# A change to a kernel

A Trainium2 kernel in raw Bass. Each change is traced through the code before it is run; then its result is given, and at the end why.

## The inputs

From the reference program:

~~~python
D_MODEL = 1024
BATCH = 1
SEQ = 256
DEPTH = 2
N_A_LAYERS = DEPTH // 2
N_B_LAYERS = DEPTH - N_A_LAYERS
RMS_EPS = 1e-6
RET_HEADS = D_MODEL // 256
RET_QK_DIM = D_MODEL // RET_HEADS
RET_V_DIM = 2 * D_MODEL // RET_HEADS
RET_IN_WIDTH = 6 * D_MODEL
RET_CHUNK = 128
RET_ROT_BASE = 10000.0
GN_EPS = 1e-6
ATT_HEADS = 16
ATT_HEAD_DIM = D_MODEL // ATT_HEADS
DIL_GROUPS = ((128, 1), (512, 4), (2048, 16))
N_GROUPS = 3
ATT_BLOCK = 128
ROPE_THETA = 500000.0
ROPE_DIMS = ATT_HEAD_DIM // 4
Q_WIDTH = N_GROUPS * ATT_HEADS * ATT_HEAD_DIM
D_FF = 2816
CONV_WIDTH = 3
MEM_LEN = 256
EPS = 1e-6
GLA_HEADS = 4
GLA_DV = 96
GLA_DK = 48
GLA_QK = GLA_HEADS * GLA_DK
GLA_WIDTH = GLA_HEADS * GLA_DV
GLA_GATE_RANK = 16
GLA_TAU = 16.0
GLA_CHUNK = 64
CONV_WIDTH_2 = 256
CONV_K = 3
MLA_HEADS = 6
MLA_NOPE = 64
MLA_ROPE = 32
MLA_V = 64
MLA_Q_RANK = 256
MLA_KV_RANK = 256
MLA_WIDTH = MLA_HEADS * MLA_V
ROPE_BASE = 10000.0
Q_BLOCK = 128
D_MIX = GLA_WIDTH + CONV_WIDTH_2 + MLA_WIDTH
def setup_inputs(seed=0):
    out = dict(first_inputs(seed))
    for name, value in second_inputs(seed + 1).items():
        if name != "x":
            out[name + "_2"] = value
    return out
def setup_inputs(seed=0):
    import zlib
    import numpy as np
    out = dict(_drawn_inputs(seed))
    spreads = {}
    factors = {'kv_norm': 3.264,
     'norm_ffn_post': 2.89,
     'ffn_conv_b': 2.833,
     'norm_mix_2': 4.492,
     'gla_b_gate_2': 44.078,
     'gla_norm_2': 64.0,
     'mla_q_norm_2': 8.0,
     'mla_kv_norm_2': 8.0,
     'norm_xattn_2': 29.041,
     'norm_mem_2': 27.652,
     'norm_final_2': 7.945}
    for name, (base, spread) in spreads.items():
        noise = np.random.default_rng([zlib.crc32(name.encode()), seed]).standard_normal(out[name].shape)
        drawn = base * np.exp(spread * noise) if base else spread * noise
        out[name] = __import__('jax').numpy.asarray(drawn.astype(out[name].dtype))
    for name, factor in factors.items():
        out[name] = (out[name] * factor).astype(out[name].dtype)
    return out
~~~

## The kernel

This version passes the check below. Parts that the changes do not touch are left out, as marked.

~~~python
from contextlib import ExitStack
import numpy as np
import concourse.bass as bass
from concourse import mybir
ALU = mybir.AluOpType
ACT = mybir.ActivationFunctionType
F32 = mybir.dt.float32
F32R = mybir.dt.float32r
I32 = mybir.dt.int32
AX_X = mybir.AxisListType.X
P = 128
SEQ = 256
NT = SEQ // P
D = 1024
KD = D // P
DEPTH = 2
RET_HEADS, RET_QK, RET_V = 4, 256, 512
RET_KT = RET_HEADS * RET_V // P
ATT_HEADS, ATT_HD, GROUPS = 16, 64, ((128, 1), (512, 4), (2048, 16))
NG = len(GROUPS)
ROPE_DIMS = ATT_HD // 4
PAIRS = ATT_HEADS // 2
PLACES = ((0, 0), (0, 1), (1, 1), (0, 2), (1, 2), (1, 0))
# ... lines 24 to 26 left out
DIL_W = SEQ + 2 * CLS
V_PLACES = tuple((h, g) for g in range(NG) for h in range(2))
PW = 2 * NG * ATT_HD
ITEMS = 2 * NG
# ... lines 31 to 40 left out
MLA_H, NOPE, MROPE, MV = 6, 64, 32, 64
MQK = NOPE + MROPE
MLA_W = MLA_H * MV
MLA_PAIRS = MLA_H // 2
RANK = 256
MEM_H, MEM_HD = 4, 128
SEAM_HEADS = (3, 2, 1, 0)
EPS = 1e-6
# ... lines 49 to 53 left out
CW = 2048
RAW = 3
RING = 3
# ... lines 57 to 60 left out
def weight_blocks():
# ... lines 62 to 81 left out
    for b in range(PAIRS):
        at = lambda places: np.concatenate([r(ATT_HD) + g * gw + (2 * b + h) * ATT_HD for h, g in places])
        tiles = np.concatenate([at(PLACES), at(PLACES) + 2 * NG * gw]).reshape(ITEMS // 2, 2 * P)
# ... lines 85 to 91 left out
    both = lambda p, q, u: np.concatenate([r(P) + CUT[s] + u * P for s in (p, q)])
# ... lines 93 to 117 left out
COLS = {}
# ... lines 119 to 160 left out
    after = (same & (tok[:, None] > tok[None, :])).astype(f)
# ... lines 162 to 164 left out
def hybrid_stack(nc, x_in, x_cols_in, wstream, cols_d, rows_in, gate_in, mem_in, mem_cols_in, pos_in, ident_d, ret_in, dil_in, sec_in, out):
# ... lines 166 to 169 left out
    with ctx:
        def sb(name, shape, dt=F32):
            return ctx.enter_context(nc.sbuf_tensor(name, shape, dt))
        def sem(name):
            return ctx.enter_context(nc.semaphore(name))
        raw = sb("raw", [P, RAW, CW])
        whi = sb("whi", [P, RING, CW], F32R)
        wlo = sb("wlo", [P, RING, CW], F32R)
# ... lines 178 to 182 left out
        bhi, blo = bhl[:, :, 0, :], bhl[:, :, 1, :]
# ... lines 184 to 194 left out
        sq_sum, rstd, var_eps, half = stat[:, 0:8], stat[:, 8:16], stat[:, 16:24], stat[:, 24:32]
# ... lines 196 to 209 left out
        pair = ctx.enter_context(nc.psum_tensor("pair", [P, 2, 2, 512], F32))
        bank = ctx.enter_context(nc.psum_tensor("bank", [P, 4, 512], F32))
# ... lines 212 to 275 left out
        upto, after = tables[:, 384:512], tables[:, 512:640]
# ... lines 277 to 298 left out
        half_summed = sem("half_summed")
# ... lines 300 to 307 left out
        hi_ready, lo_ready, chunk_used = sem("hi_ready"), sem("lo_ready"), sem("chunk_used")
        half_used, half_low = sem("half_used"), sem("half_low")
        drained_a = [sem(f"drained_by_act{i}") for i in range(2)]
        drained_v = [sem(f"drained_by_dve{i}") for i in range(2)]
        turned, turned_hi, turned_lo = sem("turned"), sem("turned_hi"), sem("turned_lo")
        ssq_ready, var_ready, rstd_ready = sem("ssq_ready"), sem("var_ready"), sem("rstd_ready")
        x_ssq, x_rstd_ready = sem("x_ssq"), sem("x_rstd_ready")
        rstd_spread, spread_out, phases_out = sem("rstd_spread"), sem("spread_out"), sem("phases_out")
        x_half, gv_ready = sem("x_half"), sem("gv_ready")
# ... lines 317 to 327 left out
        gv_hi, gv_lo = sem("gv_hi"), sem("gv_lo")
# ... lines 329 to 332 left out
        gated, gated_hi, gated_lo = sem("gated"), sem("gated_hi"), sem("gated_lo")
        p_scaled = sem("p_scaled")
        p_weighed, pair_mixed = sem("p_weighed"), sem("pair_mixed")
        rope_ready, rope_sin, rope_tab = sem("rope_ready"), sem("rope_sin"), sem("rope_tab")
        pool_init = sem("pool_init")
        gla_pe, gla_act, gla_dve = sem("gla_pe"), sem("gla_act"), sem("gla_dve")
        conv_gated, conv_pool, conv_hi = sem("conv_gated"), sem("conv_pool"), sem("conv_hi")
        mem_hi, mem_lo = sem("mem_hi"), sem("mem_lo")
        mem_values_hi, pt_low = sem("mem_values_hi"), sem("pt_low")
        keys_half = sem("keys_half")
        q_hi, q_lo = sem("q_hi"), sem("q_lo")
# ... lines 344 to 350 stand in the diff
                self.n = {}
                self.by = [{"a": 0, "v": 0}, {"a": 0, "v": 0}]
            def up(self, what, k=1):
                self.n[what] = self.n.get(what, 0) + k
                return self.n[what]
            def at(self, what):
                return self.n.get(what, 0)
            def next_block(self, reader):
                p = self.block % 2
                before = dict(self.by[p])
# ... lines 361 to 369 left out
        post_scratch = cut(10000, NT, D)
# ... lines 371 to 384 left out
        def _(sp):
            n = 0
            for c, cuts in enumerate(FIRST_LOADS):
                src = wstream[starts[c]:starts[c] + P * width[c]].rearrange("(p n) -> p n", p=P)
                for i, (a, b) in enumerate(zip(cuts, cuts[1:])):
# ... lines 390 to 422 left out
            sp.wait_ge(scaled, 1)
# ... lines 424 to 426 left out
            sp.dma_start(out[P:2 * P, D // 2:D], xn[:, 1, D // 2:D]).then_inc(stored, 16)
            sp.wait_ge(stored, 16 * (NT + 1))
        @block.gpsimd
        def _(pool):
            w = Walk()
            pool.memset(xn[:, 0, 0:P], 1.0).then_inc(seeded, 1)
            pool.memset(half, -0.5).then_inc(pool_init, 1)
# ... lines 434 to 436 left out
            def inverse_root(out, n, signal, key):
                pool.wait_ge(rstd_step, w.up("step"))
                pool.tensor_tensor(out, var_eps[:, 0:n], half[:, 0:n], ALU.pow).then_inc(signal, 1)
                pool.wait_ge(signal, w.up(key))
            def rsqrt(done, count, sums, out, scale, signal=rstd_ready, key="rstd", eps=EPS):
                n = sums.shape[1]
                pool.wait_ge(done, count)
                pool.tensor_scalar(var_eps[:, 0:n], sums, scale, eps, ALU.mult, ALU.add).then_inc(rstd_step, 1)
# ... lines 445 to 448 left out
            def raw_rsqrt(eps):
                for t in range(NT):
                    pool.wait_ge(x_ssq, w.up("x_ssq"))
                    pool.tensor_scalar(x_var[:, t:t + 1], x_sq[:, t:t + 1], 1.0 / D, EPS, ALU.mult, ALU.add).then_inc(rstd_step, 1)
                    pool.wait_ge(rstd_step, w.up("step"))
                    pool.tensor_tensor(x_rstd[:, t:t + 1], x_var[:, t:t + 1], half[:, 0:1], ALU.pow).then_inc(x_rstd_ready, 1)
# ... lines 455 to 457 left out
            def post_rsqrt(eps=(D * EPS, D * EPS)):
                for t in range(NT):
                    pool.wait_ge(ssq_ready, w.up("ssq", 2))
                    pool.tensor_scalar(var_eps[:, 0:1], sq_sum[:, 2 * t:2 * t + 1], sq_sum[:, 2 * t + 1:2 * t + 2], eps[t],
                                       ALU.add, ALU.add).then_inc(rstd_step, 1)
# ... lines 463 to 468 left out
            def load_gain(row):
                into = final_row if row == DEPTH * 2 else gain_row[:, :]
                pool.dma_start(into, rows_in[row].partition_broadcast(P)).then_inc(gain_in, 16)
# ... lines 472 to 552 left out
        def _(pe):
            w = Walk()
            def product(out_ap, lhi, llo, rhi, rlo, first, last):
                pe.matmul(out_ap, lhi, rhi, start=first, stop=False, skip_group_check=True)
                pe.matmul(out_ap, lhi, rlo, start=False, stop=False, skip_group_check=True)
                return pe.matmul(out_ap, llo, rhi, start=False, stop=last, skip_group_check=True)
# ... lines 559 to 567 left out
            def tokens(reader, hi, lo, k0=0, lhs_ready=None, between=(), tile=in_order, part=None, rows_apart=False):
                p = begin_block(reader)
                name, layer, cs, ks = chunks[w.chunk]
                wd = len(cs)
                first, last = (0, wd) if part is None else (part * wd // 2, (part + 1) * wd // 2)
                left = (KD if len(ks) == 4 else len(ks))
                k = 0
                between = list(between)
                while k < left:
# ... lines 577 to 581 left out
                    slot = c % RING
                    if rows_apart and k == 0:
                        order = [("high", 0)] + [i for s in range(1, len(ks)) for i in (("high", s), ("low", s - 1))] + [("low", len(ks) - 1)]
                        for which, s in order:
                            sl = slice(s * wd, (s + 1) * wd)
# ... lines 587 to 595 left out
                            if (which, s) == order[-1]:
                                mm.then_inc(chunk_used, 1)
# ... lines 598 to 602 left out
                    for s in range(len(ks)):
# ... lines 604 to 609 left out
                        sl = slice(s * wd + first, s * wd + last)
# ... lines 611 to 614 left out
                        if s == len(ks) - 1:
                            mm.then_inc(half_used if part == 0 else chunk_used, 1)
# ... lines 617 to 619 left out
            def features(reader, hi, lo, k0=0, lhs_ready=None, between=()):
                p = begin_block(reader)
                between = list(between)
                for k in range(0, KD, 4):
# ... lines 624 to 626 left out
                    slot = c % RING
                    for s in range(4):
# ... lines 629 to 647 left out
                        for f in range(4):
                            sl = slice(s * 512 + f * P, s * 512 + (f + 1) * P)
                            kk = k0 + k + s
                            mm = product(pair[:, p, f // 2, (f % 2) * SEQ:(f % 2 + 1) * SEQ],
                                         whi[:, slot, sl], wlo[:, slot, sl], hi[:, kk, :], lo[:, kk, :],
                                         k + s == 0 and f % 2 == 0, k + s == KD - 1)
                        if s == 3:
                            mm.then_inc(chunk_used, 1)
                        if s % 2 and between:
                            between.pop(0)()
                    w.chunk += 1
            def up_tile(held=None, between=(), merged=True, alternating=False, acts=(ahl, ahl), rows=None):
                p = begin_block("v")
                between = list(between)
# ... lines 662 to 666 left out
                slot = c % RING
                if held is not None or rows is not None:
                    high_there, low_there = rows or (high_row, low_row)
                    order = [("low", k) for k in range(3)] + [i for k in range(KD - 3) for i in (("high", k), ("low", k + 3))] + [("high", k) for k in range(KD - 3, KD)]
                    for step, k in order:
# ... lines 672 to 674 left out
                        for f in range(2):
                            sl = slice((2 * k + f) * P, (2 * k + f + 1) * P)
                            if step == "low":
                                mm = pe.matmul(pair[:, p, f, SEQ:2 * SEQ], wlo[:, slot, sl], acts[f][:, k, 0, :], start=k == 0, stop=False, skip_group_check=True)
                            else:
                                both = acts[f][:, k, :, :].rearrange("p c s -> p (c s)")
                                mm = pe.matmul(pair[:, p, f, :], whi[:, slot, sl], both, start=False, stop=k == KD - 1, skip_group_check=True)
                        if held is not None and (step, k) == ("low", 1):
                            held()
                    mm.then_inc(chunk_used, 1)
                    w.chunk += 1
                    return
                def low_weights(k):
                    for f in range(2):
                        sl = slice((2 * k + f) * P, (2 * k + f + 1) * P)
                        pe.matmul(pair[:, p, f, SEQ:2 * SEQ], wlo[:, slot, sl], acts[f][:, k, 0, :], start=k == 0, stop=False, skip_group_check=True)
# ... lines 691 to 693 left out
                for k in range(KD):
                    if alternating:
                        low_weights(k)
                    for f in range(2):
                        both = acts[f][:, k, :, :].rearrange("p c s -> p (c s)")
                        sl = slice((2 * k + f) * P, (2 * k + f + 1) * P)
                        if merged:
                            mm = pe.matmul(pair[:, p, f, :], whi[:, slot, sl], both, start=False, stop=k == KD - 1, skip_group_check=True)
                        else:
                            mm = product(pair[:, p, f, 0:SEQ], whi[:, slot, sl], wlo[:, slot, sl], ahi[:, k, :], alo[:, k, :], k == 0, k == KD - 1)
                    if k == KD - 1:
                        mm.then_inc(chunk_used, 1)
# ... lines 706 to 712 stand in the diff
                slot = c % RING
                if into is None:
                    into = [bank[:, 2 * t:2 * t + 2, :] for t in range(NT)]
# ... lines 716 to 721 stand in the diff
                    todo.sort(key=lambda i: i[2])
                for i, (s, nb, t) in enumerate(todo):
                    if second_free is not None and i == len(todo) // 2:
                        for free in second_free:
                            pe.wait_ge(*free)
                    if tile_ready is not None and nb == 0 and t == 0:
                        tile_ready(s)
                    k = tiles[s]
                    sl = slice(s * D + nb * 512, s * D + (nb + 1) * 512)
# ... lines 731 to 742 stand in the diff
                into, sums_read[:] = [], []
                for t in range(NT):
                    if t and second_free is not None:
                        p, _, earlier = w.next_block("v")
                        second_free += [(reader[p], earlier[by]) for reader, by in ((drained_a, "a"), (drained_v, "v")) if earlier[by]]
                    else:
                        p = begin_block("v")
                    into.append(pair[:, p, :, :])
                    sums_read.append((drained_v[p], w.by[p]["v"]))
                return into
            def nothing():
                pass
            def turn(src, ks, dst):
                for i, k in enumerate(ks):
# ... lines 757 to 760 left out
            def added(t, k):
                if t and k in (0, 2, 4):
                    pe.wait_ge(x_half, w.up("x_half"))
                elif k == 0 or t and k == 6:
                    pe.wait_ge(x_ready, w.up("x"))
            def summed(t, k):
                if t and k == 0:
                    pe.wait_ge(x_half, w.up("x_half"))
                elif k == 0 or t and k == KD // 2:
                    pe.wait_ge(*sums_read[t])
            def seam_keys(seam, *cuts):
                hi, lo, k0 = mem_rows_of[seam]
                p, c = begin_block("a"), w.chunk
                slot = c % RING
                w.chunk += 1
                def some(first, last):
                    for k in range(first, last):
# ... lines 778 to 781 left out
                        sl = slice(k * MEM_HD, (k + 1) * MEM_HD)
                        mm = product(pair[:, p, 0, 0:SEQ], whi[:, slot, sl], wlo[:, slot, sl], hi[:, k0 + k, :], lo[:, k0 + k, :], k == 0, k == KD - 1)
                        if k == KD // 2 - 1:
                            mm.then_inc(keys_half, 1)
                        elif k == KD - 1:
                            mm.then_inc(chunk_used, 1)
# ... lines 788 to 865 left out
            def ret_mix(h):
                pe.wait_ge(decay_lo, h + 1)
                pe.wait_ge(drained_v[r_vpair[h][0]], r_vpair[h][1])
# ... lines 869 to 872 left out
                for i, (t, kt) in enumerate(((0, 0), (1, 0), (1, 1))):
                    sl = slice(i * P, (i + 1) * P)
# ... lines 875 to 898 left out
            second_free = []
            into = summed_in_pairs(second_free)
            base = w.at("turn") - 2 * (RET_HEADS - 1)
            last = RET_HEADS - 1
# ... lines 903 to 907 left out
            def ffn(l):
# ... lines 909 to 911 left out
                for j in range(UPS + 1):
# ... lines 913 to 917 left out
                    if j:
                        i = j - 1
                        to_model(bhi, blo, (2 * (i % 4), 2 * (i % 4) + 1), i == 0, i == UPS - 1,
                                 tile_ready=lambda s: pe.wait_ge(gv_lo, base + 2 * i + s + 1))
# ... lines 922 to 1006 left out
            second_free = []
            into = summed_in_pairs(second_free)
            steps = [lambda: scores_and_mix(c), nothing, nothing, nothing]
            for i in range(2):
                pe.wait_ge(o_split, 2 * (i + 1))
                to_model(bhi, blo, (KD + 2 * i, KD + 2 * i + 1), i == 0, False, into, steps[2 * i:2 * i + 2],
                         second_free=None if i else second_free)
            def dil_out(i, t, nb, ending=None):
                slot = (w.chunk + i // 2) % RING
                sl = slice(i % 2 * D + nb * 512, i % 2 * D + (nb + 1) * 512)
# ... lines 1017 to 1023 left out
            quarters = ((0, 0), (0, 1), (1, 0), (1, 1))
# ... lines 1025 to 1045 left out
            for l in range(DEPTH):
# ... lines 1047 to 1212 left out
                second_free = []
                into = summed_in_pairs(second_free)
                for i, k in enumerate(range(0, KD, 2)):
# ... lines 1216 to 1221 left out
                    to_model(bhi, blo, MIX_TILES[k:k + 2], k == 0, k == KD - 2, into, between=() if k else [mla_out],
                             second_free=None if k else second_free)
# ... lines 1224 to 1244 left out
                def mem_mix(h):
# ... lines 1246 to 1248 left out
                    elif h:
                        pe.wait_ge(gv_lo, w.at("gv"))
                    d = slice(h * MEM_HD, (h + 1) * MEM_HD)
                    for m in range(2):
                        mm = product(bank[:, mix_bank(h), 0:SEQ], e_vhi[:, m, d], e_vlo[:, m, d], e_pthi[h % 2][:, m, :], e_ptlo[h % 2][:, m, :],
                                     m == 0, m == 1)
                    mm.then_inc(mixed, 1)
                    w.up("gv")
# ... lines 1257 to 1263 left out
                up_tile(between=[first_scores])
# ... lines 1265 to 1270 left out
                tokens("v", bhi, blo, k0=KD, between=[lambda: mem_pturn(0), second_scores, lambda: (mem_scores(3), mem_mix(1))])
                v_done = drained("v")
                gv = w.at("gv")
                mem_pturn(2)
                second_free = []
                into = summed_in_pairs(second_free)
                pe.wait_ge(gv_lo, gv)
                def third_mix():
                    mem_pturn(3)
                    pe.wait_ge(*v_done)
                    mem_mix(2)
# ... lines 1282 to 1288 stand in the diff
            w = Walk()
            act.wait_ge(pool_init, 3)
            act.activation(warm_exp, ones, ACT.Square).then_inc(act_step, 1)
            split = [len(FIRST_PARTS)]
            def first_hi(c, i):
                a, b = FIRST_PARTS[c][i:i + 2]
                act.wait_ge(part_in[0] if c == 0 and b <= FIRST_LOADS[0][1] else w_landed[c], 16)
                ins = act.activation(whi[:, c, a:b], raw[:, c, a:b], ACT.Copy)
                ins.then_inc(part_hi, 1)
                if b == CW:
                    act.wait_ge(part_hi, part_count(c, a))
                    act.activation(warm, half[:, 0:1], ACT.Copy).then_inc(hi_ready, 1)
            def split_hi(c):
                while split[0] <= min(c + RING, NCH - 1):
                    n = split[0]
                    act.wait_ge(w_landed[n % RAW], 16 * (n // RAW + 1))
                    if n >= RING:
                        act.wait_ge(chunk_used, n - RING + 1)
                    act.activation(whi[:, n % RING, 0:width[n]], raw[:, n % RAW, 0:width[n]], ACT.Copy).then_inc(hi_ready, 1)
                    split[0] += 1
            def used(k):
# ... lines 1310 to 1312 left out
                act.wait_ge(chunk_used, w.chunk)
            def passed():
                w.chunk += 1
                act.wait_ge(chunk_used, w.chunk)
            def catch_up():
                split_hi(w.chunk - 1)
            def row_square(t, wait):
                wait(t)
                act.activation(xn[:, t, :], x[:, t, :], ACT.Square, accum_out=x_sq[:, t:t + 1]).then_inc(x_ssq, 1)
# ... lines 1322 to 1326 left out
            def post_squares(in_pairs=False):
                first, last = (pair[:, w.next_block("v")[0], :, :] if in_pairs else bank[:, 2 * t:2 * t + 2, :] for t in range(NT))
                scratch = post_scratch[:, :, :].rearrange("p t (n c) -> p t n c", n=2)
                w.chunk += 1
                for t, sums in enumerate((first, last)):
                    for nb in range(2):
                        if t and nb:
                            act.wait_ge(chunk_used, w.chunk)
                        else:
                            act.wait_ge(half_summed, w.up("half"))
                        i = 2 * t + nb
                        act.activation(scratch[:, t, nb, :], sums[:, nb, :], ACT.Square, accum_out=sq_sum[:, i:i + 1]).then_inc(ssq_ready, 1)
            def turn_out(dst, tiles, gain, src=None, each=False, classes=False):
                g = w.up("turn") - 1
                act.wait_ge(turned, g + 1)
                for i, k in enumerate(tiles):
                    for hi, gcol in zip(dst, gain):
                        o, rows = hi[0][:, hi[1] + k, :], src[:, i * SEQ:(i + 1) * SEQ]
# ... lines 1345 to 1350 left out
            def rows_out(dst, gain, each=False, classes=False, keys=None):
                for g in range(KD // 2):
                    if keys is not None and g == 0:
                        act.wait_ge(keys_half, keys + 1)
                    elif keys is not None and g == KD // 4:
                        act.wait_ge(chunk_used, w.chunk + 1)
# ... lines 1357 to 1366 left out
            def spread_row(squared=False):
                act.wait_ge(rstd_spread, w.up("spread"))
                if squared:
                    act.activation(rstd_sq, bank[:, 0, 0:SEQ], ACT.Square).then_inc(act_step, 1)
# ... lines 1371 to 1391 left out
            def mem_high(n, g):
                hi, _, k0 = mem_rows_of[n]
# ... lines 1394 to 1515 left out
            for k in range(KD):
                if k % 2 == 0:
                    act.wait_ge(turned_lo, w.at("turn") - KD // 2 + k // 2 + 1)
                ins = act.activation(in_place(ahi[:, k, :]), by_class(bank[:, k // 2, (k % 2) * SEQ:(k % 2 + 1) * SEQ]), ACT.Copy,
                               scale=cols[:, COLS["norm_mix_pre"] + KD + k:COLS["norm_mix_pre"] + KD + k + 1])
# ... lines 1521 to 1526 left out
            def dil_exp(b, h):
# ... lines 1528 to 1530 left out
                for qt, sl in enumerate((slice(0, DIL_W), slice(DIL_W, 2 * DIL_W))):
                    act.activation(d_p[n % 2][:, sl], d_p[n % 2][:, sl], ACT.Exp, bias=shift[:, qt:qt + 1],
                                   scale=ATT_HD ** -0.5, accum_out=total[:, qt:qt + 1]).then_inc(exp_done, 1)
# ... lines 1534 to 1537 left out
            def read_values(v):
                p, n, _ = w.next_block("a")
                low, high = slice(0, CLS), slice(CLS, P)
                for t in range(NT):
                    act.activation(v[low, t, 0:2 * P], pair[low, p, t, 0:2 * P], ACT.Copy, scale=ph_rstd[low, t:t + 1]).then_inc(act_step, 1)
                    act.activation(v[high, t, :].rearrange("p (a d) -> p a d", a=3)[:, 0:3:2, :],
                                   pair[high, p, t, 0:2 * P].rearrange("p (a d) -> p a d", a=2), ACT.Copy,
                                   scale=ph_rstd[high, t:t + 1]).then_inc(act_step, 1)
# ... lines 1546 to 1609 left out
            for l in range(DEPTH):
# ... lines 1611 to 1632 left out
                for s in range(2):
                    for t in range(NT):
                        i = s * NT + t
                        sl = slice(s * RANK, (s + 1) * RANK)
# ... lines 1637 to 1699 left out
                def mla(g):
# ... lines 1701 to 1707 left out
                    if 0 <= g - 1 < MLA_H:
                        h = g - 1
                        act.wait_ge(max_ready, mla_at(l) + h + 1)
                        for qt, sl in enumerate((slice(0, P), slice(P, 384))):
                            act.activation(m_p[h % 2][:, sl], m_p[h % 2][:, sl], ACT.Exp, bias=nmx[:, qt:qt + 1],
                                           scale=MQK ** -0.5, accum_out=den[:, qt:qt + 1]).then_inc(exp_done, 1)
# ... lines 1714 to 1717 left out
                def gated_out(a):
                    act.wait_ge(gated, l * MLA_PAIRS + a + 1)
                    act.activation(bhi[:, 5 + a, :], m_oT[a], ACT.Copy).then_inc(gated_hi, 1)
                def mix_out(g):
                    tiles, gains = mix_tiles[g]
                    act.wait_ge(turned, w.up("turn"))
                    for i in range(len(tiles)):
                        ins = act.activation(bhi[:, tiles[i], :], bank[:, g, i * SEQ:(i + 1) * SEQ], ACT.Copy,
                                             scale=1.0 if gains[i] is None else cols[:, gains[i]:gains[i] + 1])
# ... lines 1727 to 1759 left out
                act.activation(bhi[:, 3:5, :], c_o, ACT.Copy).then_inc(conv_hi, 1)
# ... lines 1761 to 1766 left out
                def values_high(half):
                    p, _, _ = w.next_block("v")
                    d = slice(2 * half * MEM_HD, 2 * (half + 1) * MEM_HD)
                    for t in range(NT):
                        ins = act.activation(e_vhi[:, t, d], pair[:, p, t, 0:2 * MEM_HD], ACT.Copy, scale=mem_rstd[:, t:t + 1])
# ... lines 1772 to 1774 left out
                def q_cross(half):
                    p, _, _ = w.next_block("v")
                    act.activation(e_cross[half], pair[:, p, :, SEQ:2 * SEQ], ACT.Copy).then_inc(cross_out, 1)
# ... lines 1778 to 1781 left out
                def mem_exp(h):
# ... lines 1783 to 1786 left out
                    for t in range(NT):
                        act.activation(e_p[h % 2][:, t, :], bank[:, h % 2, t * MEM_LEN:(t + 1) * MEM_LEN], ACT.Exp,
                                       bias=nmx[:, t:t + 1], scale=q_scale[:, t:t + 1], accum_out=den[:, t:t + 1]).then_inc(exp_done, 1)
# ... lines 1790 to 1792 left out
                def mem_head(h):
                    act.wait_ge(mixed, mix_base(l) + h + 1)
                    act.activation(bhi[:, h, :], bank[:, mix_bank(h), 0:SEQ], ACT.Copy).then_inc(gv_hi, 1)
# ... lines 1796 to 1810 left out
                mem_pt(2)
                mem_pt(3)
                mem_head(2)
                catch_up()
                mem_head(3)
                if l + 1 < DEPTH:
                    for g in range(KD // 2):
                        mem_high(l + 4, g)
                passed()
                catch_up()
            summed(0)
# ... lines 1822 to 1829 stand in the diff
                act.activation(xn[:, t, 0:D // 2], xn[:, t, 0:D // 2], ACT.Copy, scale=x_rstd[:, t:t + 1]).then_inc(scaled, 1)
            act.wait_ge(scaled, 2)
            act.dma_start(out[P:2 * P, 0:D // 2], xn[:, 1, 0:D // 2]).then_inc(stored, 16)
        @block.vector
        def _(dve):
            w = Walk()
            split = [len(FIRST_PARTS)]
            def split_lo(c):
                while split[0] <= min(c + RING, NCH - 1):
                    n = split[0]
                    dve.wait_ge(hi_ready, n + 1)
                    dve.tensor_tensor(wlo[:, n % RING, 0:width[n]], raw[:, n % RAW, 0:width[n]],
                                      whi[:, n % RING, 0:width[n]].bitcast(F32), ALU.subtract).then_inc(lo_ready, 1)
                    split[0] += 1
            def split_half(last):
                n = split[0]
                part = slice(CW // 2 * last, CW // 2 * (last + 1))
                assert width[n] == CW
                dve.wait_ge(hi_ready, n + 1)
                dve.tensor_tensor(wlo[:, n % RING, part], raw[:, n % RAW, part],
                                  whi[:, n % RING, part].bitcast(F32), ALU.subtract).then_inc(lo_ready if last else half_low, 1)
                split[0] += last
            def used(k):
# ... lines 1853 to 1855 left out
                dve.wait_ge(chunk_used, w.chunk)
            def passed():
                w.chunk += 1
                dve.wait_ge(chunk_used, w.chunk)
# ... lines 1860 to 1864 left out
            def low_half(lo, src, hi, gcol, classes=False):
                if classes:
                    lo, src, hi = in_place(lo), by_class(src), in_place(hi)
                if gcol is None:
                    return dve.tensor_tensor(lo, src, hi.bitcast(F32), ALU.subtract)
                return dve.scalar_tensor_tensor(lo, src, cols[:, gcol:gcol + 1], hi.bitcast(F32), ALU.mult, ALU.subtract)
            def turn_out(dst, tiles, gain, src, each=False, classes=False):
                dve.wait_ge(turned_hi, w.up("turn"))
                for i, k in enumerate(tiles):
                    for (hi, lo, k0), gcol in zip(dst, gain):
                        ins = low_half(lo[:, k0 + k, :], src[:, i * SEQ:(i + 1) * SEQ], hi[:, k0 + k, :],
# ... lines 1876 to 1882 left out
            def add_post(in_pairs=False):
# ... lines 1884 to 1887 left out
                sums, done = [], []
                for t in range(NT):
                    if in_pairs:
                        p, n, _ = w.next_block("v")
                        sums.append(pair[:, p, :, :])
                        done.append((drained_v[p], n))
# ... lines 1894 to 1900 left out
                def weigh(t, nb):
                    dve.wait_ge(ssq_ready, w.up("ssq"))
                    ins = dve.scalar_tensor_tensor(xg[:, t, nb, :], sums[t][:, nb, :], float(D) ** 0.5, gains[:, nb, :], ALU.mult, ALU.mult)
                    ins.then_inc(done[t][0] if nb else post_ready, 1)
                dve.wait_ge(gain_in, 16 * w.up("gain"))
                weigh(0, 0)
                weigh(0, 1)
                if not in_pairs:
                    weigh(1, 0)
# ... lines 1910 to 1912 left out
                dve.scalar_tensor_tensor(x[:, 0, :], xn[:, 0, :], rstd[:, 0:1], x[:, 0, :], ALU.mult, ALU.add).then_inc(x_ready, 1)
                if in_pairs:
                    weigh(1, 0)
                weigh(1, 1)
                dve.wait_ge(post_ready, half_done[1])
                dve.wait_ge(rstd_ready, w.up("rstd"))
                for i in range(4):
                    if i == 2:
                        dve.wait_ge(*done[1])
                    sl = slice(i * D // 4, (i + 1) * D // 4)
                    ins = dve.scalar_tensor_tensor(x[:, 1, sl], xn[:, 1, sl], rstd[:, 1:2], x[:, 1, sl], ALU.mult, ALU.add)
                    ins.then_inc(x_ready if i == 3 else x_half, 1)
            def add_first_rows():
                p, n, _ = w.next_block("v")
                dve.wait_ge(half_summed, w.up("half", 2))
                x_rows = x[:, 0, :].rearrange("p (n c) -> p n c", n=2)
                dve.tensor_tensor(x_rows, x_rows, pair[:, p, :, :], ALU.add).then_inc(drained_v[p], 1)
            def add_second_rows():
                xh = x[:, :, :].rearrange("p t (n c) -> p t n c", n=2)
                p, n, _ = w.next_block("v")
                dve.wait_ge(half_summed, w.up("half"))
                dve.tensor_tensor(xh[:, 1, 0, :], xh[:, 1, 0, :], pair[:, p, 0, :], ALU.add).then_inc(x_half, 1)
                w.chunk += 1
                dve.wait_ge(chunk_used, w.chunk)
                dve.tensor_tensor(xh[:, 1, 1, :], xh[:, 1, 1, :], pair[:, p, 1, :], ALU.add).then_inc(drained_v[p], 1)
            def add_last():
                parts = [slice(i * D // 2, (i + 1) * D // 2) for i in range(2)]
                dve.wait_ge(gain_in, 16 * w.up("gain"))
                w.chunk += 1
                def add(t, i, p, signal):
                    dve.tensor_tensor(x[:, t, parts[i]], x[:, t, parts[i]], pair[:, p, i, :], ALU.add).then_inc(signal, 1)
                def weigh(t):
                    dve.wait_ge(x_half, 4 * 3 + 2 * DEPTH + t)
                    dve.tensor_tensor(xn[:, t, parts[0]], x[:, t, parts[0]], final_row[:, parts[0]], ALU.mult).then_inc(gained, 1)
                def finish(t, p, n):
                    dve.wait_ge(drained_v[p], n)
                    dve.wait_ge(x_rstd_ready, NT * (4 + 2 * DEPTH) + t + 1)
                    dve.scalar_tensor_tensor(xn[:, t, parts[1]], x[:, t, parts[1]], x_rstd[:, t:t + 1], final_row[:, parts[1]],
                                             ALU.mult, ALU.mult).then_inc(x_ready, 1)
                p0, n0, _ = w.next_block("v")
                dve.wait_ge(half_summed, w.up("half"))
                add(0, 0, p0, x_half)
                dve.wait_ge(half_summed, w.up("half"))
                add(0, 1, p0, drained_v[p0])
                weigh(0)
# ... lines 1958 to 1969 stand in the diff
                dve.wait_ge(mem_hi, w.up("mem"))
                for k in (2 * g, 2 * g + 1):
                    ins = low_half(lo[:, k0 + k, :], mem_t[n][:, k, :], hi[:, k0 + k, :], COLS["norm_mem_2"] + n // 4 * KD + k)
                ins.then_inc(mem_lo, 1)
            def first_lo(c, i):
                a, b = FIRST_PARTS[c][i:i + 2]
                n = part_count(c, a)
                dve.wait_ge(part_hi, n)
                dve.tensor_tensor(wlo[:, c, a:b], raw[:, c, a:b], whi[:, c, a:b].bitcast(F32), ALU.subtract).then_inc(part_lo, 1)
                if b == CW:
                    dve.wait_ge(part_lo, n)
                    dve.tensor_copy(warm_v, half[:, 0:1]).then_inc(lo_ready, 1)
# ... lines 1982 to 1999 left out
            def rotate(h):
# ... lines 2001 to 2003 left out
                for b in range(2):
# ... lines 2005 to 2007 left out
                    ins.then_inc(dve_step if b == 0 else drained_v[p], 1)
                dve.wait_ge(dve_step, w.up("step", 3))
                dve.wait_ge(drained_v[p], n)
                o = r_qk[h % 2]
                dve.tensor_tensor(o[:, :, 0:SEQ], r_c[:, :, 0:SEQ], r_s[:, :, SEQ:512], ALU.subtract).then_inc(rotated, 1)
                dve.tensor_tensor(o[:, :, SEQ:512], r_c[:, :, SEQ:512], r_s[:, :, 0:SEQ], ALU.add).then_inc(rotated, 1)
            def rotate_part(h, b):
                p, n, _ = w.next_block("v")
                dve.wait_ge(cross_out, w.up("cross"))
                dve.tensor_tensor(r_u, pair[:, p, :, 0:SEQ], r_cross, ALU.add).then_inc(drained_v[p], 1)
                if b == 0 and h >= 2:
                    dve.wait_ge(scored, h - 1)
                dve.wait_ge(drained_v[p], n)
# ... lines 2021 to 2026 left out
                dve.tensor_tensor(o[:, SEQ:512], r_c[:, b, SEQ:512], r_s[:, b, 0:SEQ], ALU.add).then_inc(rotated if b else dve_step, 1)
# ... lines 2028 to 2041 left out
            def values_low(h):
                p, _, _ = w.next_block("v")
                dve.wait_ge(values_hi, h + 1)
                for t in range(NT):
                    ins = dve.scalar_tensor_tensor(r_vhl[h][:, 1, t, :], pair[:, p, t, :], x_rstd[:, t:t + 1],
                                                   r_vhl[h][:, 0, t, :].bitcast(F32), ALU.mult, ALU.subtract)
                    ins.then_inc(drained_v[p] if t else dve_step, 1)
                w.up("step")
            def ret_norm(h, g_at):
# ... lines 2051 to 2057 left out
                dve.tensor_copy(sq_sum[:, 0:NT], mv[:, :, 1]).then_inc(var_ready, 1)
# ... lines 2059 to 2134 left out
            def ffn(l):
# ... lines 2136 to 2143 left out
                for i in range(FF_TILES):
                    passed()
                    p, n, _ = w.next_block("v")
                    cv, gl, gv, ug, uv = f_conv[i % 2], f_gelu[i % 2], f_gv[i % 2], f_u[i % 2][:, 0, :], f_u[i % 2][:, 1, :]
# ... lines 2148 to 2208 left out
            def dil_rope(b, j):
                tiles = d_t[b % 2][:, 2 * j:2 * j + 2, :]
# ... lines 2211 to 2251 left out
            def dil_weigh(b, h):
# ... lines 2253 to 2257 left out
                for t in range(NT):
                    sl = slice(t * DIL_W, (t + 1) * DIL_W)
# ... lines 2260 to 2327 left out
            for l in range(DEPTH):
# ... lines 2329 to 2344 left out
                for s in range(2):
                    for t in range(NT):
                        i = s * NT + t
                        sl = slice(s * RANK, (s + 1) * RANK)
# ... lines 2349 to 2455 left out
                def mla(g):
                    if 0 <= g - 2 < MLA_H:
# ... lines 2458 to 2462 left out
                        for t in range(NT):
                            sl = slice(h * MV, (h + 1) * MV)
# ... lines 2465 to 2471 left out
                def mix_out(g):
                    tiles, gains = mix_tiles[g]
# ... lines 2474 to 2616 left out
    for (name, layer, cs, ks), at in zip(chunks, starts):
# ... lines 2618 to 2644 left out
~~~

## The check

Each version is built for the chip and then run in the instruction-level simulator with its race detector on. The run must end, and the outputs must be finite and agree with the reference within bounds. A version can fail by a data race, a semaphore race, a deadlock, NaN or inf, wrong values, a read of memory that it has not written, or a refusal by the build. The simulator fills memory that was never written with NaN and refuses most reads of bytes that still belong to an earlier tile.

## Change 1, to the kernel above

~~~diff
--- before.py
+++ after.py
@@ -344,7 +344,7 @@
         o_split = sem("o_split")
         conv_lo, gate_ready = sem("conv_lo"), sem("gate_ready")
         stored = sem("stored")
-        gained, scaled, last_var = sem("gained"), sem("scaled"), sem("last_var")
+        gained, scaled, last_part, last_var = sem("gained"), sem("scaled"), sem("last_part"), sem("last_var")
         class Walk:
             def __init__(self):
                 self.chunk = self.block = 0
@@ -706,7 +706,7 @@
                     if k % 2 and between:
                         between.pop(0)()
                 w.chunk += 1
-            def to_model(hi, lo, tiles, first, last, into=None, between=(), tile_ready=None, second_free=None):
+            def to_model(hi, lo, tiles, first, last, into=None, between=(), tile_ready=None, second_free=None, quarters=False):
                 between = list(between)
                 c = w.chunk
                 pe.wait_ge(lo_ready, c + 1)
@@ -716,6 +716,8 @@
                 todo = [(s, nb, t) for s in range(len(tiles)) for nb in range(2) for t in range(NT)]
                 if last and tile_ready is not None:
                     todo.sort(key=lambda i: (i[2], i[1] if i[2] else i[0]))
+                    if quarters:
+                        del todo[-len(tiles):]
                 elif last:
                     todo.sort(key=lambda i: (i[2], i[1]))
                 if second_free is not None:
@@ -731,12 +733,20 @@
                     tk = slice(t * P, (t + 1) * P)
                     mm = product(into[t][:, nb, :], hi[:, k, tk], lo[:, k, tk], whi[:, slot, sl],
                                  wlo[:, slot, sl], first and s == 0, last and s == len(tiles) - 1)
-                    if last and s == len(tiles) - 1 and i < len(todo) - 1:
+                    if last and s == len(tiles) - 1 and (quarters or i < len(todo) - 1):
                         mm.then_inc(half_summed, 1)
-                    if i == len(todo) - 1:
+                    if i == len(todo) - 1 and not quarters:
                         mm.then_inc(chunk_used, 1)
                     if (i + 1) % 4 == 0 and between:
                         between.pop(0)()
+                if quarters:
+                    for quarter in range(2):
+                        cs = slice(quarter * 256, (quarter + 1) * 256)
+                        for s, k in enumerate(tiles):
+                            sl = slice(s * D + 512 + quarter * 256, s * D + 512 + (quarter + 1) * 256)
+                            mm = product(into[1][:, 1, cs], hi[:, k, P:2 * P], lo[:, k, P:2 * P], whi[:, slot, sl], wlo[:, slot, sl],
+                                         False, s == len(tiles) - 1)
+                        mm.then_inc(chunk_used if quarter else half_summed, 1)
                 w.chunk += 1
             sums_read = []
             def summed_in_pairs(second_free=None):
@@ -1282,7 +1292,8 @@
                 to_model(bhi, blo, (0, 1), True, False, into, between=[third_mix], second_free=second_free)
                 mem_mix(3)
                 gv = w.at("gv")
-                to_model(bhi, blo, (2, 3), False, True, into, tile_ready=lambda s: pe.wait_ge(gv_lo, gv - 1 + s))
+                to_model(bhi, blo, (2, 3), False, True, into, tile_ready=lambda s: pe.wait_ge(gv_lo, gv - 1 + s),
+                         quarters=l + 1 == DEPTH)
             assert w.chunk == NCH
         @block.scalar
         def _(act):
@@ -1822,8 +1833,12 @@
             act.activation(post_scratch[:, 0, :], x[:, 0, :], ACT.Square, scale=D ** -0.5, accum_out=x_sq[:, 0:1]).then_inc(x_ssq, 1)
             act.wait_ge(x_half, 4 * 3 + 2 * DEPTH + 1)
             act.activation(post_scratch[:, 1, 0:D // 2], x[:, 1, 0:D // 2], ACT.Square, scale=D ** -0.5, accum_out=sq_sum[:, 0:1]).then_inc(x_ssq, 1)
+            act.wait_ge(x_half, 4 * 3 + 2 * DEPTH + 2)
+            act.activation(post_scratch[:, 1, D // 2:3 * D // 4], x[:, 1, D // 2:3 * D // 4], ACT.Square, scale=D ** -0.5,
+                           accum_out=sq_sum[:, 1:2]).then_inc(x_ssq, 1)
             summed(1)
-            act.activation(post_scratch[:, 1, D // 2:D], x[:, 1, D // 2:D], ACT.Square, scale=D ** -0.5, accum_out=sq_sum[:, 1:2]).then_inc(x_ssq, 1)
+            act.activation(post_scratch[:, 1, 3 * D // 4:D], x[:, 1, 3 * D // 4:D], ACT.Square, scale=D ** -0.5,
+                           accum_out=sq_sum[:, 2:3]).then_inc(x_ssq, 1)
             for t in range(NT):
                 act.wait_ge(gained, t + 1)
                 act.wait_ge(x_rstd_ready, w.up("x_rstd"))
@@ -1958,12 +1973,19 @@
                 p1, n1, _ = w.next_block("v")
                 dve.wait_ge(half_summed, w.up("half"))
                 add(1, 0, p1, x_half)
-                weigh(1)
+                third, fourth = (slice(i * D // 4, (i + 1) * D // 4) for i in (2, 3))
+                dve.wait_ge(half_summed, w.up("half"))
+                dve.tensor_tensor(x[:, 1, third], x[:, 1, third], pair[:, p1, 1, 0:D // 4], ALU.add).then_inc(x_half, 1)
                 dve.wait_ge(chunk_used, w.chunk)
-                add(1, 1, p1, drained_v[p1])
+                dve.tensor_tensor(x[:, 1, fourth], x[:, 1, fourth], pair[:, p1, 1, D // 4:D // 2], ALU.add).then_inc(drained_v[p1], 1)
                 finish(0, p0, n0)
                 dve.wait_ge(x_ssq, NT * (4 + 2 * DEPTH) + 3)
-                dve.tensor_scalar(var_eps[:, 1:2], sq_sum[:, 0:1], sq_sum[:, 1:2], EPS, ALU.add, ALU.add).then_inc(last_var, 1)
+                dve.tensor_scalar(var_eps[:, 2:3], sq_sum[:, 0:1], sq_sum[:, 1:2], EPS, ALU.add, ALU.add).then_inc(last_part, 1)
+                dve.wait_ge(last_part, 1)
+                dve.wait_ge(x_ssq, NT * (4 + 2 * DEPTH) + 4)
+                dve.tensor_scalar(var_eps[:, 1:2], sq_sum[:, 2:3], var_eps[:, 2:3], None, ALU.add).then_inc(last_var, 1)
+                dve.wait_ge(x_half, 4 * 3 + 2 * DEPTH + 2)
+                weigh(1)
                 finish(1, p1, n1)
             def mem_low(n, g):
                 hi, lo, k0 = mem_rows_of[n]
~~~

### Trace

1. Inventory, in diff order.
 - Semaphore `last_part` is added.
 - `to_model` gains `quarters`. It drops the last two `todo` items, signals `half_summed` for every finished item, and ends with two 256-column passes into `into[1][:, 1, cs]`, which is one PSUM bank of `pair`.
 - The last layer's final `to_model` passes `quarters=l + 1 == DEPTH`.
 - ACT: row tile 1's second half is squared in two pieces, into `sq_sum[:, 1:2]` and `sq_sum[:, 2:3]`. There is one more `x_ssq` and a wait on `x_half`.
 - DVE: `add(1, 1, ...)` splits into `third` and `fourth`. `weigh(1)` moves later. The variance is summed in two instructions through `var_eps[:, 2:3]`.

2. PE order in the final `to_model`, tiles (2, 3). `todo` holds 8 items (s, nb, t), sorted by (t, nb if t else s). They are (0,0,0), (0,1,0), (1,0,0), (1,1,0), (0,0,1), (1,0,1), (0,1,1), (1,1,1). `del todo[-2:]` removes exactly the two for nb=1, t=1. Tile 1's bank 1 is then computed only by the new loop, with s=0 and s=1 for each quarter, so no product is lost or doubled.

3. Are the weight slices right? Original: `s * D + 512` to `s * D + 1024`. New, s=1: quarter 0 is 1536:1792 and quarter 1 is 1792:2048, inside CW=2048. Output columns are 0:256 and 256:512 of the 512-column bank. Left operands `hi[:, k, P:2 * P]` are the old `tk` for t=1. The shapes agree.

4. Is accumulation intact? The preceding call on tiles (0, 1) has `first=True`, so `start` at s=0 opens this bank and its matmuls set the bits across all 512 columns. The new products pass `first` as False, so both quarters add onto existing sums and no clear intervenes. `features` already writes half-bank outputs with separate stops under `skip_group_check=True`. Values are sound here.

5. `tile_ready` fires for (0,0,0) and (1,0,0), with `gv_lo` at `gv - 1` and `gv`. Both precede the quarter passes on the same engine, so the operands are ready.

6. `half_summed` count. Before: (1,0,0), (1,1,0), (1,0,1), three. Now those three plus quarter 0, four. (1,0,1) is i=5, the last remaining item, and `quarters or` admits it. Quarter 1 gives the single `chunk_used`. DVE takes `w.up("half")` for add(0,0), add(0,1), add(1,0) and `third`: four. Counts match, with one incrementing engine.

7. `x_half`: the base formula is 4*3+2*DEPTH = 16. add(0,0) reaches 16 (the wait in `weigh(0)`), add(1,0) reaches 17, `third` reaches 18. ACT waits for 17 and then 18, and DVE waits for 18 before `weigh(1)`. All increments come from DVE, whose progress to 18 depends only on PE and its own earlier adds, so no cycle forms here.

8. `x_ssq`: the base is NT*(4+2*DEPTH) = 16. The squares give 17 (tile 0), 18 (first half), 19 (third quarter), 20 (fourth). DVE's wait for 19 covers `sq_sum[:, 0:1]` and `[:, 1:2]`; its wait for 20 covers `[:, 2:3]`. ACT is a strict FIFO. Each threshold covers what is read.

9. Variance: `var_eps[:, 2:3]` = s0 + s1 + EPS, then a wait on `last_part` 1, then `sq_sum[:, 2:3]` + that value into `var_eps[:, 1:2]`. EPS enters once. Each square has scale D ** -0.5, so the pieces sum to the mean square. The [P, 1] pointer scalar is a legal Vector operand in SBUF, at the same start partition. Both columns lie inside the 8-wide `sq_sum` and `var_eps` slices. Old contents of `sq_sum[:, 2:3]` were last read by Pool's `rsqrt`, whose result gates the later x rows that lead here.

10. Does moving `weigh(1)` break ACT or the tail? It still increments `gained` to 2 after `gained` 1. ACT scales tile 1 after `gained` 2 and `x_rstd_ready`. DVE reaches `weigh(1)` having waited only for ACT squares, which come before ACT's `gained` waits. No deadlock. `finish(1, ...)` reads x columns 512:1024 after `x_half` 18 and `drained_v`, covering both quarter writes. Pool's tile 1 wait is left out; `last_var` is still incremented once.

11. PSUM bank access around the new signal. PE issues quarter 0 and signals `half_summed` on its last matmul. With no wait it then issues quarter 1's six matmuls into `into[1][:, 1, 256:512]`. DVE waits for that `half_summed`, then reads `pair[:, p1, 1, 0:D // 4]`. `pair` is `[P, 2, 2, 512]` F32, so [p1, 1] is exactly one 2 KiB bank and both accesses span all 128 partitions. The columns are disjoint; the bank and all four quadrants are the same.

12. Does anything order quarter 1's writes against the `third` read? DVE's wait on `chunk_used` stands after the `third` add. PE has no wait between the quarters. So nothing does. The Trainium skill's PSUM page says that two engines in one bank × quadrant at once collide even at disjoint columns, and asks for semaphores by bank, not by address.

13. Could timing alone keep them apart? After quarter 0, PE still has six 256-column matmuls. DVE may be late from add(1, 0), but nothing fixes that; the purpose of the split is this overlap, and lateness is not an order.

14. Comparison with the surrounding code. In the old loop every `half_summed` ended a bank: PE went on to another `nb` or `t`. In `post_squares` and `weigh`, DVE waits for `ssq_ready` before reading the same sums that ACT has only read, a wait that fits bank exclusion. The new signal is the first printed one given in mid-bank here.

15. Weighing. Counts, accumulation, variance and the moved `weigh(1)` hold. One fault stands: PE writes of columns 256:512 and the DVE read of 0:256 in bank `pair[:, p1, 1]` are unordered. The forecast is a PSUM bank conflict. The residual chance of a pass is that the checker judges by bytes, or by times that happen not to overlap.

Verdict before the run: it fails with a data race (chance of passing: 14 in 100).

### Result

The version failed with a data race.

~~~text
PsumBankConflict: PSUM bank conflict (core 0): DVE READ(pair) and the earlier PE WRITE(pair) both use PSUM bank 1, partitions 0-31, and nothing orders them: the earlier instruction is PE instruction #6793 and engine DVE is only synchronized with PE instructions through #6787.
Prior Instruction I-8506 :  PE Matmult out=[dt.float32@pair_set+768:[[2048, 128], [1, 256]]] in=[dt.float32r@whi_set+3840:[[6144, 128], [1, 256]], dt.float32r@bhl_set+1920:[[8192, 128], [1, 128]]] start_tensor_calc=False stop_tensor_calc=True tile_size=(128, 128) tile_position=(0, 0)  update:S[chunk_used]++1
Current Instruction I-13021 : DVE TensorTensor wait:S[half_summed]>=25 out=[dt.float32@x_set+1536:[[2048, 128], [1, 256]]] in=[dt.float32@x_set+1536:[[2048, 128], [1, 256]], dt.float32@pair_set+512:[[2048, 128], [1, 256]]] op=AluOpType.add  update:S[x_half]++1
~~~

## Trying a fix

Steps 11 and 12 found it. PE #6793 is quarter 1's last matmul, at `pair_set+768`; DVE reads `pair_set+512` after `half_summed>=25`, synchronized through #6787. PE must await that read before quarter 1: `x_half` 18 marks it. Delaying DVE until `chunk_used` would undo the split.

~~~diff
--- before.py
+++ after.py
@@ -743,4 +743,6 @@
                     for quarter in range(2):
                         cs = slice(quarter * 256, (quarter + 1) * 256)
+                        if quarter:
+                            pe.wait_ge(x_half, 4 * 3 + 2 * DEPTH + 2)
                         for s, k in enumerate(tiles):
                             sl = slice(s * D + 512 + quarter * 256, s * D + 512 + (quarter + 1) * 256)
~~~

The `third` add alone raises `x_half` from 17 to 18, so its bank read ends before quarter 1 writes; `chunk_used` orders the `fourth` add after those writes. DVE reaches 18 needing only quarter 0 and earlier signals, so no cycle forms. ACT can still square the third quarter beside quarter 1. The remaining risks are an `x_half` base that rests partly on left-out lines, and a later fault in the moved `sq_sum` and `var_eps` columns. Chance of passing: 88 in 100.

The patched version passed the check.

The patch cures the fault: the run confirms that the `x_half` wait orders the `third` read before quarter 1's writes, and that the forecast's feared base count and columns hold in the simulator. The patched version was not run on a chip. It gives up the overlap of the `third` add with quarter 1's matmuls; the split squares stay. Moving the `third` add behind `chunk_used` would also order the bank.

## Why change 1 failed

The deciding rule is on the Trainium skill's PSUM page and in the message: two engines must be ordered by bank and quadrant, even at disjoint columns. Before the change, DVE waited for `chunk_used` before `add(1, 1, p1, drained_v[p1])`, so PE had finished the whole bank.

A chip can fail too if the accesses overlap: the page reports `PSUM_COLLISION` and wrong read data. The failing version was not run there.

The trace in hindsight. Steps 11 to 13 decided it.

Step 7 is false in "depends only on PE and its own earlier adds": `add_last` first waits on `gain_in`, which the row load that Pool issues raises.

Step 10 is false in "having waited only for ACT squares": before `weigh(1)` DVE also waits on `half_summed` and `chunk_used`, and `finish(0, p0, n0)` waits on `drained_v` and on `x_rstd_ready`, which Pool raises. Its deadlock check therefore left out Pool; the patched version ran to its end, so there is no deadlock.

Step 14 is false in "the first printed one given in mid-bank": `keys_half` is raised at `k == KD // 2 - 1` while `pair[:, p, 0, 0:SEQ]` is still accumulating.

Step 10's tail rested on the left-out Pool lines for `last_var`; the passing run bears it out. The failing run settles step 15's doubt: for two engines in one PSUM bank and quadrant the checker judges by bank and by ordering, not by bytes or by times.

To carry over. When a completion signal is moved to the middle of a PSUM bank so that a reader can start early, check that something orders whatever the writer still issues into that bank and quadrant against the reader's access; disjoint columns do not separate the two engines.
